# A change to a kernel

A Trainium2 kernel in raw Bass. Each change is traced through the code before it is run; then its result is given, and at the end why.

## The inputs

From the reference program:

~~~python
D_MODEL = 1024
BATCH = 1
SEQ = 512
DEPTH = 2
GRID_W = 64
CTX_LEN = 256
EPS = 1e-6
F32 = jnp.float32
N_EVEN = (DEPTH + 1) // 2
N_ODD = DEPTH // 2
SSD_HEADS = 16
SSD_HEAD_DIM = 64
SSD_INNER = SSD_HEADS * SSD_HEAD_DIM
SSD_GROUPS = 2
SSD_R = SSD_HEADS // SSD_GROUPS
SSD_STATE = 128
SSD_BC = SSD_GROUPS * SSD_STATE
SSD_CHUNK = 128
DT_MIN = 1e-3
DT_MAX = 1e-1
MLSTM_HEADS = 4
MLSTM_QK_DIM = 128
MLSTM_V_DIM = 256
MLSTM_QK = MLSTM_HEADS * MLSTM_QK_DIM
MLSTM_INNER = MLSTM_HEADS * MLSTM_V_DIM
MLSTM_CHUNK = 128
CONV_K = 3
CONV_CH = SSD_INNER + 2 * SSD_BC + 2 * MLSTM_QK
CONV_SPLITS = (SSD_INNER, SSD_BC, SSD_BC, MLSTM_QK, MLSTM_QK)
EVEN_SPLITS = (CONV_CH, SSD_INNER, MLSTM_INNER, MLSTM_INNER, 2 * SSD_HEADS, 2 * MLSTM_HEADS, 2 * MLSTM_HEADS)
EVEN_PROJ = sum(EVEN_SPLITS)
EVEN_MIX = SSD_INNER + MLSTM_INNER
ATT_HEAD_DIM = 64
SWA_HEADS = 8
SWA_KV_HEADS = 2
DENSE_HEADS = 8
DENSE_KV_HEADS = 2
WINDOW = 128
BLOCK = 128
ROPE_THETA = 10000.0
N_GROUPS = 4
~~~

The reference program's inputs, by name, type and shape:

~~~text
x: float32 [1, 512, 1024]
c: float32 [1, 1024]
ctx: float32 [1, 256, 1024]
c_ctx: float32 [1024]
ada_w: float32 [2, 1024, 6144]
ada_b: float32 [2, 6144]
norm1_w: float32 [2, 1024]
norm2_w: float32 [2, 1024]
ev_w_in: float32 [1, 1024, 5680]
ev_conv_w: float32 [1, 3, 2560]
ev_conv_b: float32 [1, 2560]
ev_dt_bias: float32 [1, 2, 16]
ev_a_log: float32 [1, 2, 16]
ev_d_skip: float32 [1, 16]
ev_ssd_norm_w: float32 [1, 1024]
ev_ig_bias: float32 [1, 2, 4]
ev_fg_bias: float32 [1, 2, 4]
ev_mlstm_norm_w: float32 [1, 1024]
ev_w_out: float32 [1, 2048, 1024]
od_w_in: float32 [1, 1024, 1536]
od_sink: float32 [1, 8]
od_q_norm_w: float32 [1, 64]
od_k_norm_w: float32 [1, 64]
od_w_out: float32 [1, 1024, 1024]
moe_w_group: float32 [2, 1024, 4]
moe_w_expert: float32 [2, 1024, 16]
moe_w_gate: float32 [2, 4, 4, 1024, 256]
moe_w_up: float32 [2, 4, 4, 1024, 256]
moe_w_down: float32 [2, 4, 4, 256, 1024]
final_norm_w: float32 [1024]
~~~

## The kernel

This version passes the check below. Parts that the changes do not touch are left out, as marked.

~~~python
from contextlib import ExitStack
import numpy as np
import concourse.bass as bass
from concourse import mybir
from concourse.alu_op_type import AluOpType as ALU
F32 = mybir.dt.float32
BF16 = mybir.dt.bfloat16
I32 = mybir.dt.int32
ACT = mybir.ActivationFunctionType
AX = mybir.AxisListType
P = 128
D = 1024
KD = D // P
DEPTH = 2
CTX, SEQ = 256, 512
TOK = CTX + SEQ
NT = TOK // P
CT = CTX // P
EPS = 1e-6
BANK = 512
SSD_HEADS, SSD_P, SSD_GROUPS, SSD_STATE = 16, 64, 2, 128
ML_HEADS, ML_QK, ML_V = 4, 128, 256
# ... lines 23 to 36 left out
        self.eng, self.sem, self.base, self.n = eng, sem, 0, 0
# ... lines 38 to 47 left out
class Kit:
    def __init__(self, nc, A, out, stack):
        self.nc, self.A, self.out, self.stack = nc, A, out, stack
        self.nsem, self.sems = 0, []
        self.consts = self.keep("consts", [P, NCONST])
        self.pcol = self.keep("pcol", [P, NCOL])
        self.mcol = self.keep("mcol", [P, 2, DEPTH, 2, KD])
        self.scale1 = self.keep("scale1", [P, 2, DEPTH, KD])
        self.ccol = self.keep("ccol", [P, KD, 32])
    def sem(self, name):
        self.nsem += 1
        self.sems.append(self.nc.alloc_semaphore(name=f"{name}_{self.nsem}"))
        return self.sems[-1]
# ... lines 61 to 68 left out
    def keep(self, name, shape, dt=F32):
        return self.stack.enter_context(self.nc.sbuf_tensor(name, shape, dt))
def phase_front(kit):
    nc, A, consts, aT = kit.nc, kit.A, kit.consts, kit.aT
    with ExitStack() as st:
        sb = lambda n, s, d=F32: st.enter_context(nc.sbuf_tensor(f"fr_{n}", s, d))
        ps = lambda n, s: st.enter_context(nc.psum_tensor(f"fr_{n}", s, F32))
        crow, csil = sb("crow", [16, P]), sb("csil", [16, P])
        prow = sb("prow", [NCOL, P])
        bias, row = sb("bias", [P, BANK]), sb("row", [P, BANK])
        w = sb("w", [P, KD, ADA_W])
        x, xn, junk = sb("x", [P, NT, D]), sb("xn", [P, NT, D]), sb("junk", [P, D])
        ss, rs = sb("ss", [P, NT]), sb("rs", [P, NT])
        ps_c, ps_m, ps_p = ps("ps_c", [P, BANK]), ps("ps_m", [P, BANK]), ps("ps_p", [P, BANK])
        ps_x = [ps(f"ps_x{j}", [P, KD, P]) for j in range(2)]
        S = lambda n: kit.sem("fr_" + n)
        c_loaded, consts_loaded, bias_cleared, bias_loaded, rows_loaded, ccol_clear = (
            S(n) for n in ("c_loaded", "consts_loaded", "bias_cleared", "bias_loaded", "rows_loaded", "ccol_clear"))
        w_loaded, x_loaded = [S(f"w_loaded{k}") for k in range(KD)], [S(f"x_loaded{T}") for T in range(NT)]
        silu_done, c_turned, ccol_ready, mod_ready, row_ready, p_turned, pcol_ready, m_turned, mcol_ready, scaled = (
            S(n) for n in ("silu_done", "c_turned", "ccol_ready", "mod_ready", "row_ready", "p_turned", "pcol_ready", "m_turned", "mcol_ready", "scaled"))
        ss_ready, rs_half, rs_ready, xn_ready, x_turned, act_out, dve_out = (
            S(n) for n in ("ss_ready", "rs_half", "rs_ready", "xn_ready", "x_turned", "act_out", "dve_out"))
# ... lines 92 to 195 left out
ADA_W = 4 * BANK
ADA_UNITS = DEPTH * 6 * D // ADA_W
def ada_slot(nc, out, ccol, k, w):
    for j in range(4):
        last = nc.tensor.matmul(out[32 * j:32 * j + 32, :], ccol[:, k, :], w[:, j * BANK:(j + 1) * BANK],
                                start=(k == 0), stop=(k == KD - 1))
# ... lines 202 to 204 left out
    for cond in range(2):
# ... lines 206 to 208 left out
    for cond in range(2):
# ... lines 210 to 230 left out
    kit.w_tail = scope.enter_context(kit.nc.sbuf_tensor("ie_w_tail", [P, KD, TAILW], F32))
    kit.w_conv = [scope.enter_context(kit.nc.sbuf_tensor(f"ie_w_conv{h}", [P, KD, 2 * P], F32)) for h in range(2)]
    kit.tail_clear, kit.tail_loaded = kit.sem("ie_tail_clear"), kit.sem("ie_tail_loaded")
    kit.w_loaded = [kit.sem(f"ie_w_loaded{h}") for h in range(2)]
    def clear_first(nc):
        nc.gpsimd.memset(kit.w_tail[:, :, :], 0.0).then_inc(kit.tail_clear, 1)
    def load_first(sp):
        sp.wait_ge(kit.tail_clear, 1)
        for at, src, n in ((0, 0, NDT), (32, NDT, NML), (64, NDT + NML, NML)):
            sp.dma_start(kit.w_tail[:, :, at:at + n], w_in[:, :, TAIL0 + src:TAIL0 + src + n]).then_inc(kit.tail_loaded, 16)
        for h in range(2):
            sp.dma_start(kit.w_conv[h][:, :, :], w_in[:, :, h * 2 * P:(h + 1) * 2 * P]).then_inc(kit.w_loaded[h], 16)
    kit.clear_first, kit.load_first = clear_first, load_first
def phase_in_even(kit):
    nc, A, consts, aT, pcol = kit.nc, kit.A, kit.consts, kit.aT, kit.pcol
# ... lines 246 to 251 left out
    GROUPS = ZBLOCKS * NT
    ADA_SLOTS = (ADA_UNITS - 1) * KD
    TB = ((0, BANK), (BANK, TOK))
    with ExitStack() as st:
        sb = lambda n, s, d=F32: st.enter_context(nc.sbuf_tensor(f"ie_{n}", s, d))
# ... lines 257 to 281 left out
        S = lambda n: kit.sem("ie_" + n)
        keep_clear, zeros_ready, y_cleared = S("keep_clear"), S("zeros_ready"), S("y_cleared")
        small_loaded, tail_ready, tail_taken = S("small_loaded"), S("tail_ready"), S("tail_taken")
        tail_loaded, w_loaded = kit.tail_loaded, kit.w_loaded
# ... lines 286 to 290 left out
        turned, tok_ready, mm_done = S("turned"), S("tok_ready"), S("mm_done")
# ... lines 292 to 316 left out
        def gates(dve, V, ch):
            TT, TS, STT, SCAN = V.tensor_tensor, V.tensor_scalar, V.scalar_tensor_tensor, V.tensor_tensor_scan
# ... lines 319 to 556 left out
        def _(act):
            with act.Fori(0, ITER) as i:
                for h in range(2):
                    for t in range(2):
                        c = i * 4 + 2 * h + t
                        act.wait_ge(u_ready, c + 1)
                        nc.scalar.activation(y[h][t][:, :], pu[t][:, 0:TOK], ACT.Identity, scale=pcol[:, bass.ds(c + (COL_W + NCH), 1)],
                                             bias=pcol[:, bass.ds(c + COL_B, 1)]).then_inc(y_begun, 1)
# ... lines 565 to 639 left out
def phase_recurrent(kit):
    nc, consts = kit.nc, kit.consts
    HD, MV = SSD_HEADS * SSD_P, ML_HEADS * ML_V
    NV1 = ML_V + 1
    feat_v = kit.feat[8:NCH, :, :].rearrange("c p t -> p c t")
    with ExitStack() as st:
        sb = lambda n, s, d=F32: st.enter_context(nc.sbuf_tensor(f"rc_{n}", s, d))
        two = lambda n, s: [sb(f"{n}{d}", s) for d in range(2)]
        ps = lambda n, s: st.enter_context(nc.psum_tensor(f"rc_{n}", s, F32))
# ... lines 649 to 664 left out
        S = lambda n: kit.sem("rc_" + n)
# ... lines 666 to 673 left out
        scores_taken, mt_ready, pt_ready, yoff_taken, yo_ready, num_taken, ho_ready, h_ready, c_ready = (
# ... lines 675 to 701 left out
        def _(pool):
# ... lines 703 to 719 left out
            def step(i, d, T, turn):
# ... lines 721 to 724 left out
                for dst, c in ((xdt, 0), (xde, 96)):
                    cols = colS[d][:, c + 16 * d:c + 16 * d + 16].unsqueeze(2).to_broadcast([P, SSD_HEADS, SSD_P])
# ... lines 727 to 743 left out
        def _(act):
            def step(i, d, T, turn):
# ... lines 746 to 763 left out
                for h in range(ML_HEADS):
                    last = nc.scalar.activation(inter[d][:, h, :], ps_n[:, h * ML_V:(h + 1) * ML_V], ACT.Copy,
                                                scale=colM[d][:, 32 + 4 * d + h:33 + 4 * d + h])
# ... lines 767 to 769 left out
        def _(pe):
            MM = nc.tensor.matmul
# ... lines 772 to 815 left out
        def _(dve):
            V = nc.vector
            TT, STT = V.tensor_tensor, V.scalar_tensor_tensor
# ... lines 819 to 881 left out
def phase_out(kit, layer, sources, w_out, K, h_out):
    nc, A, consts = kit.nc, kit.A, kit.consts
    even = layer == 0
    NG_S, NG_M = SSD_GROUPS, ML_HEADS
    W_S, W_M = D // NG_S, D // NG_M
    base_mod = layer * 6 * D
    with ExitStack() as st:
        sb = lambda n, s, d=F32: st.enter_context(nc.sbuf_tensor(f"po{layer}_{n}", s, d))
        ps = lambda n, s: st.enter_context(nc.psum_tensor(f"po{layer}_{n}", s, F32))
        w = sb("w", [P, K, D])
        gate, sc2, sh2 = ([sb(f"{n}{s}", [P, D]) for s in range(len(sources))] for n in ("gate", "sc2", "sh2"))
# ... lines 893 to 895 left out
        junk = sb("junk", [P, D])
# ... lines 897 to 905 left out
        S = lambda n: kit.sem(f"po{layer}_" + n)
        passed = S("passed")
        w_loaded, skip_loaded, rows_loaded, w_ready, s2_ready = [S(f"w_loaded{c}") for c in range(2)], S("skip_loaded"), S("rows_loaded"), S("w_ready"), S("s2_ready")
# ... lines 909 to 911 left out
        turned, yT_act, yT_dve, y_ready, gated, h_ready, sq_ready, r2_half, r2_ready, n_ready, tm_ready, t_ready = (
            S(n) for n in ("turned", "yT_act", "yT_dve", "y_ready", "gated", "h_ready", "sq_ready", "r2_half", "r2_ready", "n_ready", "tm_ready", "t_ready"))
        h_stored, t_stored = [S(f"h_stored{j}") for j in range(2)], S("t_stored")
# ... lines 915 to 921 left out
        groups, before = [], 0
        for s, (src, tile0, tiles, cond) in enumerate(sources):
# ... lines 924 to 943 left out
        def _(sp):
            if even:
                sp.dma_start(dsk[:, :], A["ev_d_skip"][0].partition_broadcast(P)).then_inc(skip_loaded, 16)
            def load(T, n, m, j, src, t, s, more):
                rows_T = bass.ds(T * P, P)
# ... lines 949 to 991 left out
        def _(act):
            ACTV = nc.scalar.activation
# ... lines 994 to 1042 left out
            if even:
                act.wait_ge(w_loaded[0], 16)
# ... lines 1045 to 1048 left out
            for n in range(count):
# ... lines 1050 to 1053 left out
                nc.scalar.copy(tT[:, half, :], ps_t[:, half, :]).then_inc(tT_ready, 1)
        @block.vector
        def _(dve):
            V = nc.vector
            TT, TS, STT = V.tensor_tensor, V.tensor_scalar, V.scalar_tensor_tensor
            ch = Chain(dve, chain_v)
            LINKS = (3 if even else 0) + 1
            def prepare(T, n):
                yrow = src_y[:, bass.ds(T, 1), :].rearrange("p a x -> p (a x)")
                if even:
# ... lines 1064 to 1070 left out
                    V.reciprocal(ss[:, 0:6], ss[:, 0:6]).then_inc(rs_half, 1)
# ... lines 1072 to 1074 left out
                    for g in range(NG_M):
                        cols = slice(g * W_M, (g + 1) * W_M)
# ... lines 1077 to 1085 left out
            def take_turned(n):
                dve.wait_ge(turned, n + 1)
                V.tensor_copy(yT[:, K // 2:K, :], ps_t[:, K // 2:K, :]).then_inc(yT_dve, 1)
            def step(T, n, m, j, src, t, s, more):
# ... lines 1090 to 1093 left out
                TT(n1[:, :], ps_y[:, :], gate[s][:, :], ALU.mult).then_inc(gated, 1)
# ... lines 1095 to 1098 left out
                dve.wait_ge(sq_ready, n + 1)
                ch(TS(s2[:, 0:1], s2[:, 0:1], 1.0 / D, EPS, ALU.mult, ALU.add))
                V.reciprocal(s2[:, 1:2], s2[:, 0:1]).then_inc(r2_half, 1)
# ... lines 1102 to 1106 left out
            if even:
                dve.wait_ge(w_loaded[1], 16)
# ... lines 1109 to 1112 left out
            for s in range(len(groups)):
                STT(sc2[s][:, :], sc2[s][:, :], 1.0, w2[:, :], ALU.add, ALU.mult).then_inc(s2_ready, 1)
# ... lines 1115 to 1119 left out
        def _(pe):
            pe.sem_inc(mix_free, 1)
            pe.sem_inc(y_taken, 1)
            def turn(n):
# ... lines 1124 to 1126 left out
                last.then_inc(turned, 1)
                pe.wait_ge(turned, n + 1)
# ... lines 1129 to 1143 left out
            else:
                for c in range(2):
                    pe.wait_ge(w_loaded[c], 16)
# ... lines 1147 to 1178 left out
def phase_route(kit, layer, tile0, N):
    nc, consts = kit.nc, kit.consts
    with ExitStack() as st:
        sb = lambda n, s, d=F32: st.enter_context(nc.sbuf_tensor(f"rt{layer}_{n}", s, d))
# ... lines 1183 to 1194 left out
        tok_i = sb("tok_i", [P, NT], I32)
        list_i, list_f = sb("list_i", [NCK, P], I32), sb("list_f", [NCK, P])
        ps_list = st.enter_context(nc.psum_tensor(f"rt{layer}_ps_list", [P, BANK], F32))
        ps_rank = st.enter_context(nc.psum_tensor(f"rt{layer}_ps_rank", [P, BANK], F32))
        ps_tot = st.enter_context(nc.psum_tensor(f"rt{layer}_ps_tot", [P, BANK], F32))
        S = lambda n: kit.sem(f"rt{layer}_" + n)
        tab_loaded, cleared, zeroed, exp_asked, exp_given, chosen, counted, placed, scattered, listed = (
            S(n) for n in ("tab_loaded", "cleared", "zeroed", "exp_asked", "exp_given", "chosen", "counted", "placed", "scattered", "listed"))
        list_ready, list_turned, chain_v = S("list_ready"), S("list_turned"), S("chain_v")
        block = st.enter_context(nc.Block())
        @block.sync
        def _(sp):
# ... lines 1207 to 1212 stand in the diff
        def _(pool):
            nc.gpsimd.memset(zero[:, :], 0).then_inc(cleared, 1)
            pool.wait_ge(placed, 1)
            pool.wait_ge(zeroed, 16)
            for n in range(N):
                for a in range(2):
                    pool.indirect_dma_start(out=kit.slot_tok, out_offset=bass.IndirectOffsetOnAxis(ap=kit.pos[:, n, a:a + 1], axis=0),
                                            in_=tok_i[:, tile0 + n:tile0 + n + 1], in_offset=None).then_inc(scattered, 16)
            pool.wait_ge(scattered, 16 * 2 * N)
        @block.scalar
        def _(act):
            act.wait_ge(exp_asked, 1)
# ... lines 1225 to 1228 left out
        def _(pe):
# ... lines 1230 to 1238 left out
            nc.tensor.transpose(ps_list[:, 0:NCK], list_f[:, :], consts[0:NCK, 0:NCK]).then_inc(list_turned, 1)
        @block.vector
        def _(dve):
            V = nc.vector
            TT, TS, STT, RED = V.tensor_tensor, V.tensor_scalar, V.scalar_tensor_tensor, V.tensor_reduce
# ... lines 1244 to 1301 left out
def phase_experts(kit, layer, N):
    nc, A, consts = kit.nc, kit.A, kit.consts
    pairs_max = (N * P * 2 + NEXP * (P - 1)) // P // 2 + 1
    with ExitStack() as st:
        sb = lambda n, s, d=F32: st.enter_context(nc.sbuf_tensor(f"ex{layer}_{n}", s, d))
        ps = lambda n, s: st.enter_context(nc.psum_tensor(f"ex{layer}_{n}", s, F32))
# ... lines 1308 to 1312 left out
        ps_x, ps_h, ps_d = ps("ps_x", [P, KD, P]), ps("ps_h", [P, BANK]), ps("ps_d", [P, D])
        S = lambda n: kit.sem(f"ex{layer}_" + n)
        passed = S("passed")
        wgu_loaded, wd_loaded, x_loaded, y_stored = ([S(f"{n}{j}") for j in range(2)] for n in ("wgu_loaded", "wd_loaded", "x_loaded", "y_stored"))
# ... lines 1317 to 1334 left out
        def _(pool):
            def gather(c, s, m):
                pool.wait_ge(x_free[s], m)
                nc.gpsimd.tensor_copy(idx[s][:, :], kit.slots_in[:, bass.ds(c, 1)]).then_inc(idx_ready, 1)
                wait_alone(pool, idx_ready, c + 1, passed)
                pool.indirect_dma_start(out=xg[s][:, :], out_offset=None, in_=kit.t,
                                        in_offset=bass.IndirectOffsetOnAxis(ap=idx[s][:, 0:1], axis=0)).then_inc(x_loaded[s], 16)
# ... lines 1342 to 1346 left out
            pool.wait_ge(x_loaded[0], n * 16 + 16)
        @block.tensor
        def _(pe):
# ... lines 1350 to 1352 left out
            def turn_x(c, s, m):
                pe.wait_ge(x_loaded[s], m * 16)
                pe.wait_ge(xT_act, c + 1)
                pe.wait_ge(xT_dve, c + 1)
                for k in range(KD):
                    last = nc.tensor.transpose(ps_x[:, k, :], xg[s][:, k * P:(k + 1) * P], consts[:, 0:P])
                last.then_inc(x_turned, 1)
# ... lines 1360 to 1391 left out
        def _(act):
# ... lines 1393 to 1396 left out
            def take_x(c, s):
                act.wait_ge(x_turned, c + 1)
                nc.scalar.copy(xT[s][:, 0:KD // 2, :], ps_x[:, 0:KD // 2, :]).then_inc(xT_act, 1)
            take_x(0, 0)
            with act.Fori(0, pairs(act)) as i:
                for s in range(2):
# ... lines 1403 to 1408 left out
                    nc.scalar.copy(y[s][:, 0:BANK], ps_d[:, 0:BANK]).then_inc(y_act, 1)
# ... lines 1410 to 1417 left out
        def _(dve):
# ... lines 1419 to 1421 left out
            def take_x(c, s):
                dve.wait_ge(x_turned, c + 1)
                V.tensor_copy(xT[s][:, KD // 2:KD, :], ps_x[:, KD // 2:KD, :]).then_inc(xT_dve, 1)
# ... lines 1425 to 1436 left out
def phase_combine(kit, layer, h_in, h_out, sources, final):
    nc, A, consts = kit.nc, kit.A, kit.consts
    with ExitStack() as st:
        sb = lambda n, s, d=F32: st.enter_context(nc.sbuf_tensor(f"cb{layer}_{n}", s, d))
        two = lambda n, s, d=F32: [sb(f"{n}{j}", s, d) for j in range(2)]
        x, ya, yb, xn = two("x", [P, D]), two("ya", [P, D]), two("yb", [P, D]), two("xn", [P, D])
        idx = two("idx", [P, 2], I32)
        ss, rs = sb("ss", [P, 2, 2]), sb("rs", [P, 2])
        junk = sb("junk", [P, D])
        gate = [sb(f"gate{s}", [P, D]) for s in range(len(sources))]
        fw = sb("fw", [P, D]) if final else None
        ps = [st.enter_context(nc.psum_tensor(f"cb{layer}_ps{j}", [P, KD, P], F32)) for j in range(2)]
        S = lambda n: kit.sem(f"cb{layer}_" + n)
        passed = S("passed")
        rows_loaded, x_loaded, y_loaded, h_stored, o_stored = S("rows_loaded"), *([S(f"{n}{j}") for j in range(2)] for n in ("x_loaded", "y_loaded", "h_stored", "o_stored"))
        x_free, idx_ready, h_ready, sq_ready, r_half, rs_ready, xn_ready, turned, act_out, dve_out, read = (
            S(n) for n in ("x_free", "idx_ready", "h_ready", "sq_ready", "r_half", "rs_ready", "xn_ready", "turned", "act_out", "dve_out", "read"))
        chain_v = S("chain_v")
        groups, before = [], 0
        for s, (tile0, tiles, cond) in enumerate(sources):
# ... lines 1457 to 1462 left out
        def tiles_of(eng, body, ch=None, links=0):
# ... lines 1464 to 1472 left out
        def _(sp):
            for tile0, pairs, cond, s, base in groups:
                sp.dma_start(gate[s][:, :], kit.mod[cond, gate_at:gate_at + D].partition_broadcast(P)).then_inc(rows_loaded, 16)
            if final:
                sp.dma_start(fw[:, :], A["final_norm_w"].partition_broadcast(P)).then_inc(rows_loaded, 16)
            def load(T, n, m, j, cond, s):
                sp.wait_ge(x_free, n + 1)
                sp.dma_start(x[j][:, :], h_in[bass.ds(T * P, P), :]).then_inc(x_loaded[j], 16)
            tiles_of(sp, load)
        @block.gpsimd
        def _(pool):
# ... lines 1484 to 1486 left out
            def step(T, n, m, j, cond, s):
                pool.wait_ge(x_free, n + 1)
                nc.gpsimd.tensor_copy(idx[j][:, :], kit.pos[:, bass.ds(n, 1), :].rearrange("p a b -> p (a b)")).then_inc(idx_ready, 1)
                wait_alone(pool, idx_ready, n + 1, passed)
                for a, dst in enumerate((ya, yb)):
                    pool.indirect_dma_start(out=dst[j][:, :], out_offset=None, in_=kit.y,
                                            in_offset=bass.IndirectOffsetOnAxis(ap=idx[j][:, a:a + 1], axis=0)).then_inc(y_loaded[j], 16)
            def finish(T, n, m, j, cond, s):
                if final:
                    pool.wait_ge(xn_ready, n + 1)
                    pool.dma_start(out_rows[bass.ds((T - first) * P, P), :], xn[j][:, :]).then_inc(o_stored[j], 16)
                    pool.wait_ge(o_stored[j], m * 16 + 16)
                else:
                    pool.wait_ge(h_ready, n + 1)
                    pool.dma_start(out_rows[bass.ds(T * P, P), :], x[j][:, :]).then_inc(h_stored[j], 16)
                    pool.wait_ge(h_stored[j], m * 16 + 16)
                    pool.wait_ge(xn_ready, n + 1)
# ... lines 1504 to 1510 left out
        def _(act):
            ACTV = nc.scalar.activation
            def step(T, n, m, j, cond, s):
                act.wait_ge(h_ready, n + 1)
                ACTV(junk[:, :], x[j][:, :], ACT.Square, accum_out=ss[:, j, 0:1]).then_inc(sq_ready, 1)
                act.wait_ge(r_half, n + 1)
                nc.scalar.sqrt(rs[:, j:j + 1], ss[:, j, 1:2]).then_inc(rs_ready, 1)
                if not final:
                    act.wait_ge(rs_ready, n + 1)
                    ACTV(xn[j][:, :], x[j][:, :], ACT.Copy, scale=rs[:, j:j + 1]).then_inc(xn_ready, 1)
                    act.wait_ge(turned, n + 1)
                    for k in range(KD // 2):
                        last = ACTV(kit.aT[:, k, bass.ds(T * P, P)], ps[j][:, k, :], ACT.Identity, scale=kit.scale1[:, cond, 1, k:k + 1],
                                    bias=kit.mcol[:, cond, 1, 0, k:k + 1])
                    last.then_inc(act_out, 1)
            tiles_of(act, step)
        @block.vector
        def _(dve):
            V = nc.vector
            TT, TS, STT = V.tensor_tensor, V.tensor_scalar, V.scalar_tensor_tensor
            ch = Chain(dve, chain_v)
            dve.wait_ge(rows_loaded, 16 * (len(groups) + (1 if final else 0)))
            def step(T, n, m, j, cond, s):
                dve.wait_ge(y_loaded[j], m * 32 + 32)
                dve.wait_ge(x_loaded[j], m * 16 + 16)
# ... lines 1536 to 1539 left out
                TT(x[j][:, :], x[j][:, :], ya[j][:, :], ALU.add).then_inc(h_ready, 1)
                dve.wait_ge(sq_ready, n + 1)
                ch(TS(ss[:, j, 0:1], ss[:, j, 0:1], 1.0 / D, EPS, ALU.mult, ALU.add))
                V.reciprocal(ss[:, j, 1:2], ss[:, j, 0:1]).then_inc(r_half, 1)
                if final:
                    dve.wait_ge(rs_ready, n + 1)
                    STT(xn[j][:, :], x[j][:, :], rs[:, j:j + 1], fw[:, :], ALU.mult, ALU.mult).then_inc(xn_ready, 1)
                else:
                    dve.wait_ge(turned, n + 1)
# ... lines 1549 to 1551 left out
                    last.then_inc(dve_out, 1)
            tiles_of(dve, step, ch, 4)
        if not final:
            @block.tensor
            def _(pe):
                def step(T, n, m, j, cond, s):
                    pe.wait_ge(xn_ready, n + 1)
                    for k in range(KD):
                        last = nc.tensor.transpose(ps[j][:, k, :], xn[j][:, k * P:(k + 1) * P], consts[:, 0:P])
                    last.then_inc(turned, 1)
                tiles_of(pe, step)
HD, HEADS, KVH = 64, 8, 2
QKV = 1536
HALF_W = 768
NR = HEADS + KVH
SCALE = HD ** -0.5
NROPE = 2 * HD // 2
def host_rope():
    rows = SEQ // 64
    row = np.repeat(np.arange(rows), 64).astype(np.float32)
    col = (np.arange(rows * 64) % 64).astype(np.float32)
# ... lines 1573 to 1595 stand in the diff
            S(n) for n in ("r_half", "rs_ready", "turned_ready", "q_turned", "k_turned", "q_taken", "k_taken"))
        chain_v = S("chain_v")
        KV, QS, QD = range(3)
# ... lines 1599 to 1623 stand in the diff
                    else:
                        at = 0 if c == QS else HALF_W
                        last = MM(ps_w[c][:, :], lhsT, w[:, k, at:at + 512], start=(k == 0), stop=(k == KD - 1))
                last.then_inc(done[c], 1)
            def turn(T):
                pe.wait_ge(turned_ready, T + 1)
                if T:
                    pe.wait_ge(k_taken, T)
                for half in range(2):
                    last = TR(ps_k[:, half, :], proj[:, T, half * HALF_W + 512:half * HALF_W + 640], consts[:, 0:P])
                last.then_inc(k_turned, 1)
                if T >= CT:
                    if T > CT:
                        pe.wait_ge(q_taken, T - CT)
                    for half in range(2):
# ... lines 1639 to 1661 stand in the diff
                if T > CT:
                    act.wait_ge(q_turned, T - CT)
                    nc.scalar.copy(qT[:, T - 1 - CT, :, :], ps_q[:, :, :]).then_inc(q_taken, 1)
            act.wait_ge(q_turned, NT - CT)
            nc.scalar.copy(qT[:, NT - 1 - CT, :, :], ps_q[:, :, :]).then_inc(q_taken, 1)
# ... lines 1667 to 1679 stand in the diff
                dve.wait_ge(taken[KV], T + 1)
                if T >= CT:
                    dve.wait_ge(taken[QD], T - CT + 1)
                    dve.wait_ge(taken[QS], T - CT + 1)
                ch(TT(sq[:, h0:NR, :], x, x, ALU.mult))
                ch(V.tensor_reduce(ss[:, 0, h0:NR], sq[:, h0:NR, :], AX.X, ALU.add))
                ch(TS(ss[:, 0, h0:NR], ss[:, 0, h0:NR], 1.0 / HD, EPS, ALU.mult, ALU.add))
                V.reciprocal(ss[:, 1, h0:NR], ss[:, 0, h0:NR]).then_inc(r_half, 1)
                if T:
                    take_k(T - 1)
                dve.wait_ge(rs_ready, T + 1)
                ch(TT(x, x, rs[:, h0:NR].unsqueeze(2).to_broadcast([P, n, HD]), ALU.mult))
                last = TT(x, x, wn[:, h0:NR, :], ALU.mult)
                if T >= CT:
                    ch(last)
                    t = T - CT
                    pairs = proj[:, T, :].rearrange("p (a n) -> p a n", a=2)[:, :, 0:NR * HD].rearrange("p a (h x two) -> p a h x two", h=NR, two=2)
                    x1, x2 = pairs[:, :, :, :, 0], pairs[:, :, :, :, 1]
                    cs, sn = (rope[:, t, c * 32:c * 32 + 32].unsqueeze(1).to_broadcast([P, NR, 32]) for c in range(2))
                    for half in range(2):
                        for dst, src, tab in ((t1, x1, cs), (t2, x2, sn), (t3, x1, sn), (t4, x2, cs)):
                            last = TT(dst[:, half], src[:, half], tab, ALU.mult)
                    ch(last)
                    ks = slice(HEADS, NR)
                    TT(x1[:, :, ks], t1[:, :, ks], t2[:, :, ks], ALU.subtract)
                    TT(x2[:, :, ks], t3[:, :, ks], t4[:, :, ks], ALU.add)
                    if t:
                        dve.wait_ge(q_turned, t)
                    for half in range(2):
                        for two, (a, b), op in ((0, (t1, t2), ALU.subtract), (1, (t3, t4), ALU.add)):
                            dst = qrot[:, half].rearrange("p j (u x two) -> p u j x two", u=2, two=2)[:, :, :, :, two]
# ... lines 1711 to 1716 stand in the diff
    NQ = NT - CT
    GROUPS = [(kind, j) for kind in range(2) for j in range(4)]
    NG = len(GROUPS)
    KEYS = (CTX + 3 * P, TOK)
    BANKS = (0, 1, 2, 0)
    with ExitStack() as st:
        sb = lambda n, s, d=F32: st.enter_context(nc.sbuf_tensor(f"at_{n}", s, d))
        ps = lambda n, s: st.enter_context(nc.psum_tensor(f"at_{n}", s, F32))
        mask = sb("mask", [P, NQ, KEYS[0]])
        qs, kwin = sb("qs", [P, NG, P]), sb("kwin", [P, 3 * P])
        sc = [[sb(f"sc{b}{u}", [P, TOK]) for u in range(2)] for b in range(2)]
        pT = [[sb(f"pT{b}{u}", [P, TOK]) for u in range(2)] for b in range(2)]
        sink, sink8 = sb("sink", [P, 2, 4]), sb("sink8", [P, 2, 4])
        mx, neg, rsum, es, rec = (sb(n, [P, 2, 2]) for n in ("mx", "neg", "rsum", "es", "rec"))
        ps_s = [ps(f"ps_s{u}", [P, 2 * BANK]) for u in range(2)]
        ps_t = [ps(f"ps_t{b}", [P, BANK]) for b in range(3)]
        ps_o = ps("ps_o", [P, BANK])
        S = lambda n: kit.sem("at_" + n)
# ... lines 1735 to 1744 left out
        def _(sp):
            sp.dma_start(sink[:, :, :].rearrange("p u j -> p (u j)"), A["od_sink"].rearrange("a h -> (a h)").partition_broadcast(P)).then_inc(sink_loaded, 16)
        @block.gpsimd
        def _(pool):
# ... lines 1749 to 1757 left out
            with pool.Fori(0, NQ) as i:
                pool.wait_ge(q_used, i + 1)
                G.tensor_copy(kwin[:, :], kT[:, 0, bass.ds(i * P + P, 3 * P)])
                G.tensor_copy(qs[:, :, :].rearrange("p g q -> p (g q)"), qT[:, bass.ds(i, 1), :, :].rearrange("p a g q -> p (a g q)")).then_inc(q_ready, 1)
        @block.tensor
        def _(pe):
            MM, TR = nc.tensor.matmul, nc.tensor.transpose
# ... lines 1765 to 1781 left out
            def weigh(i, g):
                kind, j = GROUPS[g]
                n = i * NG + g
                for u in range(2):
                    pe.wait_ge(p_ready, n * 2 + u + 3)
                    for h in range(2):
                        at = (g * 4 + u * 2 + h) % 4
# ... lines 1789 to 1814 left out
        def _(act):
# ... lines 1816 to 1818 left out
            ACTV = nc.scalar.activation
            def soften(i, g):
# ... lines 1821 to 1823 left out
                for u in range(2):
# ... lines 1825 to 1827 left out
                    ACTV(sc[b][u][:, 0:KEYS[kind]], src[:, 0:KEYS[kind]], ACT.Exp, scale=SCALE, bias=neg[:, b, u:u + 1],
                         accum_out=rsum[:, b, u:u + 1]).then_inc(p_ready, 1)
            def copy(i, g):
                n = i * NG + g
                for u in range(2):
                    act.wait_ge(t_ready, n * 4 + u * 2 + 1)
                    bank = BANKS[u * 2]
                    nc.scalar.copy(pT[g % 2][u][:, 0:3 * P], ps_t[bank][:, 0:3 * P]).then_inc(t_act, 1)
# ... lines 1836 to 1842 left out
        def _(dve):
            V = nc.vector
            TT, TS = V.tensor_tensor, V.tensor_scalar
# ... lines 1846 to 1851 left out
            def largest(i, g, u):
# ... lines 1853 to 1860 left out
                if u == 1:
                    if kind == 0:
                        ch(TT(mx[:, b, :], mx[:, b, :], sink8[:, :, j], ALU.max))
                    TS(neg[:, b, :], mx[:, b, :], -SCALE, None, ALU.mult).then_inc(neg_ready, 1)
            def copy(i, g, u):
                kind, j = GROUPS[g]
                n = i * NG + g
                dve.wait_ge(t_ready, n * 4 + u * 2 + 2)
                w = len(tiles(kind, 1)) * P
                V.tensor_copy(pT[g % 2][u][:, 3 * P:3 * P + w], ps_t[BANKS[u * 2 + 1]][:, 0:w]).then_inc(t_dve, 1)
            def normalise(i, g):
# ... lines 1872 to 1877 left out
                at = kind * 512
                dst = kit.yacc[:, bass.ds(i + CT, 1), at:at + 512].rearrange("p a (u j x) -> p (a u) j x", u=2, j=4)[:, :, j, :]
                TT(dst, ps_o[:, 0:2 * HD].rearrange("p (u x) -> p u x", u=2), rec[:, b, :].unsqueeze(2).to_broadcast([P, 2, HD]), ALU.mult).then_inc(o_taken, 1)
# ... lines 1881 to 1891 left out
def program(nc, A, out):
    with ExitStack() as stack:
        kit = Kit(nc, A, out, stack)
        kit.mod = kit.dram("mod", [2, DEPTH * 6 * D])
        kit.feat, kit.tokc, kit.zvo = kit.dram("feat", [NCH, P, TOK]), kit.dram("tokc", [TOK, CONV_CH]), kit.dram("zvo", [TOK, ZVO])
        kit.ac_rows, kit.M_rows = kit.dram("ac_rows", [NDT, TOK]), kit.dram("M_rows", [NML, TOK])
        kit.cd_rows, kit.sd_rows = kit.dram("cd_rows", [NDT, NT]), kit.dram("sd_rows", [NML, NT])
        kit.h_mid, kit.h_next, kit.t = (kit.dram(n, [TOK, D]) for n in ("h_mid", "h_next", "t"))
        kit.y, kit.slot_tok = kit.dram("y", [MAXCH * P, D]), kit.dram("slot_tok", [NCK * P, 1], I32)
        kit.logits, kit.wts = kit.keep("logits", [P, NT, 20]), kit.keep("wts", [P, NT, 2])
        kit.pos, kit.plan = kit.keep("pos", [P, NT, 2], I32), kit.keep("plan", [P, NCK + 1], I32)
        kit.slots_in = kit.keep("slots_in", [P, NCK], I32)
        def hold(scope, name, shape):
            return scope.enter_context(nc.sbuf_tensor(name, shape, F32))
        with ExitStack() as scope:
            kit.tokS, kit.tokM = hold(scope, "tokS", [P, NT, P]), hold(scope, "tokM", [P, NT, P])
            with ExitStack() as inner:
                kit.aT = hold(inner, "aT_even", [P, KD, TOK])
                begin_in_even(kit, inner)
                phase_front(kit)
                phase_in_even(kit)
            kit.recycle()
            kit.yacc, kit.hacc = hold(scope, "yacc_even", [P, NT + 1, D]), hold(scope, "hacc", [P, NT + 1, D])
            phase_recurrent(kit)
# ... lines 1916 to 1930 stand in the diff
        phase_route(kit, 1, CT, NT - CT)
        phase_experts(kit, 1, NT - CT)
        phase_combine(kit, 1, kit.h_mid, None, [(CT, NT - CT, 0)], True)
_INS = ["x", "c", "ctx", "c_ctx", "ada_w", "ada_b", "norm1_w", "norm2_w", "ev_w_in", "ev_conv_w", "ev_conv_b", "ev_dt_bias",
        "ev_a_log", "ev_d_skip", "ev_ssd_norm_w", "ev_ig_bias", "ev_fg_bias", "ev_mlstm_norm_w", "ev_w_out", "od_w_in", "od_sink",
        "od_q_norm_w", "od_k_norm_w", "od_w_out", "moe_w_group", "moe_w_expert", "moe_w_gate", "moe_w_up", "moe_w_down", "final_norm_w"]
def kernel(**inputs):
    import numpy as _np
    import concourse.bacc as _bacc
    from concourse import mybir as _mybir
    from concourse.bass_utils import run_bass_kernel_spmd as _run
    nc = _bacc.Bacc("TRN2", target_bir_lowering=False, num_devices=1)
    arrays, A = {}, {}
    tables = {"consts": host_consts(), "route": host_route(), "rope": host_rope()}
    for name in _INS + list(tables):
        a = tables[name] if name in tables else _np.ascontiguousarray(inputs[name])
        arrays[f"in_{name}_dram"] = a
        A[name] = nc.dram_tensor(f"in_{name}_dram", a.shape, _mybir.dt.from_np(a.dtype), kind="ExternalInput").ap()
# ... lines 1949 to 1952 left out
~~~

## The check

Each version is built for the chip and then run in the instruction-level simulator with its race detector on. The run must end, and the outputs must be finite and agree with the reference within bounds. A version can fail by a data race, a semaphore race, a deadlock, NaN or inf, wrong values, a read of memory that it has not written, or a refusal by the build. The simulator fills memory that was never written with NaN and refuses most reads of bytes that still belong to an earlier tile.

## Change 1, to the kernel above

~~~diff
--- before.py
+++ after.py
@@ -1207,6 +1207,8 @@
             sp.dma_start(tab[:, :], kit.A["route"]).then_inc(tab_loaded, 16)
             sp.wait_ge(cleared, 1)
             sp.dma_start(kit.slot_tok.rearrange("(p c) o -> p (c o)", p=P), zero[:, :]).then_inc(zeroed, 16)
+            if layer == 0:
+                kit.load_odd(sp)
             sp.wait_ge(scattered, 16 * 2 * N)
             sp.dma_start(list_i[:, :], kit.slot_tok.rearrange("(c p) o -> c (p o)", p=P)).then_inc(listed, 16)
         @block.gpsimd
@@ -1573,23 +1575,52 @@
     inv = (np.float32(10000.0) ** (-np.arange(0, 32, 2, dtype=np.float32) / np.float32(32))).astype(np.float32)
     ang = np.concatenate([row[:, None] * inv, col[:, None] * inv], axis=-1).astype(np.float32)
     return np.concatenate([np.cos(ang), np.sin(ang)], axis=-1).astype(np.float32)
+def begin_in_odd(kit, scope):
+    nc, A = kit.nc, kit.A
+    sb = lambda n, s: scope.enter_context(nc.sbuf_tensor(f"io_{n}", s, F32))
+    kit.od_w = sb("w", [P, KD, QKV])
+    kit.wn, kit.rope = sb("wn", [P, NR, HD]), sb("rope", [P, NT - CT, NROPE])
+    kit.cx, kit.cgate = [sb(f"x{j}", [P, D]) for j in range(3)], [sb(f"gate{s}", [P, D]) for s in range(2)]
+    S = lambda n: kit.sem("io_" + n)
+    kit.od_loaded, kit.small_loaded, kit.gate_loaded = [S(f"od_loaded{c}") for c in range(3)], S("small_loaded"), S("gate_loaded")
+    kit.cx_loaded = [S(f"cx_loaded{j}") for j in range(3)]
+    w_view = A["od_w_in"][0].rearrange("(k p) n -> p k n", p=P)
+    def load_first(sp):
+        for s, cond in ((0, 1), (1, 0)):
+            sp.dma_start(kit.cgate[s][:, :], kit.mod[cond, 5 * D:6 * D].partition_broadcast(P)).then_inc(kit.gate_loaded, 16)
+        for n in range(3):
+            sp.dma_start(kit.cx[n][:, :], kit.h_mid[n * P:(n + 1) * P, :]).then_inc(kit.cx_loaded[n], 16)
+        for c, cols in ((0, (512, 768)), (0, (1280, 1536)), (1, (0, 512)), (2, (768, 1280))):
+            sp.dma_start(kit.od_w[:, :, cols[0]:cols[1]], w_view[:, :, cols[0]:cols[1]]).then_inc(kit.od_loaded[c], 16)
+        sp.dma_start(kit.rope[:, :, :], A["rope"].rearrange("(t p) c -> p t c", p=P)).then_inc(kit.small_loaded, 16)
+        sp.dma_start(kit.wn[:, 0:HEADS, :], A["od_q_norm_w"].rearrange("a d -> (a d)").partition_broadcast(P).unsqueeze(1).to_broadcast([P, HEADS, HD])).then_inc(kit.small_loaded, 16)
+        sp.dma_start(kit.wn[:, HEADS:NR, :], A["od_k_norm_w"].rearrange("a d -> (a d)").partition_broadcast(P).unsqueeze(1).to_broadcast([P, KVH, HD])).then_inc(kit.small_loaded, 16)
+    kit.load_odd = load_first
 def phase_in_odd(kit):
-    nc, A, consts, aT, proj, qT, kT = kit.nc, kit.A, kit.consts, kit.aT, kit.proj, kit.qT, kit.kT
+    nc, A, consts, proj, qT, kT = kit.nc, kit.A, kit.consts, kit.proj, kit.qT, kit.kT
+    w, wn, rope, x, gate = kit.od_w, kit.wn, kit.rope, kit.cx, kit.cgate
+    RING = len(x)
     with ExitStack() as st:
         sb = lambda n, s, d=F32: st.enter_context(nc.sbuf_tensor(f"io_{n}", s, d))
         ps = lambda n, s: st.enter_context(nc.psum_tensor(f"io_{n}", s, F32))
-        w = sb("w", [P, KD, QKV])
-        wn = sb("wn", [P, NR, HD])
-        rope = sb("rope", [P, NT - CT, NROPE])
+        ya, yb = ([sb(f"{n}{j}", [P, D]) for j in range(RING)] for n in ("ya", "yb"))
+        xn = yb
+        junk = sb("junk", [P, D])
+        aT = [sb(f"aT{j}", [P, KD, P]) for j in range(2)]
+        css, crs = sb("css", [P, RING, 2]), sb("crs", [P, RING])
         sq, t1, t2 = sb("sq", [P, NR, HD]), sb("t1", [P, 2, NR, HD // 2]), sb("t2", [P, 2, NR, HD // 2])
         t3, t4 = sb("t3", [P, 2, NR, HD // 2]), sb("t4", [P, 2, NR, HD // 2])
         qrot = sb("qrot", [P, 2, 4, P])
         ss, rs = sb("ss", [P, 2, NR]), sb("rs", [P, NR])
+        ps_x = ps("ps_x", [P, KD, P])
         ps_w = [ps(f"ps_w{c}", [P, BANK]) for c in range(3)]
         ps_q = ps("ps_q", [P, 2 * 4, P])
         ps_k = ps("ps_k", [P, 2, P])
         S = lambda n: kit.sem("io_" + n)
-        w_loaded, small_loaded, spare_ready = [S(f"w_loaded{c}") for c in range(3)], S("small_loaded"), S("spare_ready")
+        y_loaded, x_loaded, w_loaded = [S(f"y_loaded{j}") for j in range(RING)], kit.cx_loaded, kit.od_loaded
+        h_stored = [S(f"h_stored{n}") for n in range(NT)]
+        first_scaled, summed, h_ready, sq_ready, rc_half, rc_ready, xn_ready, turned, act_out, dve_out = (
+            S(n) for n in ("first_scaled", "summed", "h_ready", "sq_ready", "rc_half", "rc_ready", "xn_ready", "turned", "act_out", "dve_out"))
         done = [S(f"done{c}") for c in range(3)]
         taken = [S(f"taken{c}") for c in range(3)]
         r_half, rs_ready, turned_ready, q_turned, k_turned, q_taken, k_taken = (
@@ -1599,25 +1630,56 @@
         block = st.enter_context(nc.Block())
         @block.sync
         def _(sp):
-            wv = A["od_w_in"][0].rearrange("(k p) n -> p k n", p=P)
-            for c, cols in ((KV, (512, 768)), (KV, (1280, 1536)), (QS, (0, 512)), (QD, (768, 1280))):
-                sp.dma_start(w[:, :, cols[0]:cols[1]], wv[:, :, cols[0]:cols[1]]).then_inc(w_loaded[c], 16)
-            sp.dma_start(rope[:, :, :], A["rope"].rearrange("(t p) c -> p t c", p=P)).then_inc(small_loaded, 16)
-            sp.dma_start(wn[:, 0:HEADS, :], A["od_q_norm_w"].rearrange("a d -> (a d)").partition_broadcast(P).unsqueeze(1).to_broadcast([P, HEADS, HD])).then_inc(small_loaded, 16)
-            sp.dma_start(wn[:, HEADS:NR, :], A["od_k_norm_w"].rearrange("a d -> (a d)").partition_broadcast(P).unsqueeze(1).to_broadcast([P, KVH, HD])).then_inc(small_loaded, 16)
+            for n in range(NT):
+                rows_T = slice(n * P, (n + 1) * P)
+                if n >= RING:
+                    sp.wait_ge(xn_ready, n - RING + 1)
+                    if n - RING >= CT:
+                        sp.wait_ge(h_stored[n - RING], 16)
+                    sp.dma_start(x[n % RING][:, :], kit.h_mid[rows_T, :]).then_inc(x_loaded[n % RING], 16)
         @block.gpsimd
         def _(pool):
+            def gather(n):
+                j = n % RING
+                if n >= RING:
+                    pool.wait_ge(turned, n - RING + 1)
+                    pool.wait_ge(summed, (n - RING + 1) * 2)
+                for a, dst in enumerate((ya, yb)):
+                    pool.indirect_dma_start(out=dst[j][:, :], out_offset=None, in_=kit.y,
+                                            in_offset=bass.IndirectOffsetOnAxis(ap=kit.pos[:, n, a:a + 1], axis=0)).then_inc(y_loaded[j], 16)
+            for n in range(RING):
+                gather(n)
             nc.gpsimd.memset(proj[:, NT, :], 0.0)
             nc.gpsimd.memset(kT[:, :, NT * P:(NT + 1) * P], 0.0)
+            for n in range(NT):
+                if n >= CT:
+                    pool.wait_ge(h_ready, n + 1)
+                    pool.dma_start(kit.h_next[n * P:(n + 1) * P, :], x[n % RING][:, :]).then_inc(h_stored[n], 16)
+                if n + RING < NT:
+                    gather(n + RING)
+            for n in range(CT, NT):
+                pool.wait_ge(h_stored[n], 16)
         @block.tensor
         def _(pe):
             MM, TR = nc.tensor.matmul, nc.tensor.transpose
+            def turn_x(n):
+                pe.wait_ge(xn_ready, n + 1)
+                if n:
+                    pe.wait_ge(act_out, n)
+                    pe.wait_ge(dve_out, n)
+                for k in range(KD):
+                    last = TR(ps_x[:, k, :], xn[n % RING][:, k * P:(k + 1) * P], consts[:, 0:P])
+                last.then_inc(turned, 1)
             def product(c, T, n):
-                pe.wait_ge(w_loaded[c], 32 if c == KV else 16)
+                if n == 0:
+                    pe.wait_ge(w_loaded[c], 32 if c == KV else 16)
+                if c == KV:
+                    pe.wait_ge(act_out, T + 1)
+                    pe.wait_ge(dve_out, T + 1)
                 if n:
                     pe.wait_ge(taken[c], n)
                 for k in range(KD):
-                    lhsT = aT[:, k, T * P:(T + 1) * P]
+                    lhsT = aT[T % 2][:, k, :]
                     if c == KV:
                         last = MM(ps_w[c][:, :].rearrange("p (a n) -> p a n", a=2), lhsT,
                                   w[:, k, :].rearrange("p (a n) -> p a n", a=2)[:, :, 512:768], start=(k == 0), stop=(k == KD - 1))
@@ -1639,23 +1701,56 @@
                         for j in range(4):
                             last = TR(ps_q[:, half * 4 + j, :], qrot[:, half, j, :], consts[:, 0:P])
                     last.then_inc(q_turned, 1)
+            turn_x(0)
             for T in range(NT):
                 product(KV, T, T)
                 if T >= CT:
                     product(QS, T, T - CT)
+                if T + 1 < NT:
+                    turn_x(T + 1)
+                if T >= CT:
                     product(QD, T, T - CT)
                 if T:
                     turn(T - 1)
             turn(NT - 1)
         @block.scalar
         def _(act):
+            ACTV = nc.scalar.activation
+            def norm(n):
+                j = n % RING
+                act.wait_ge(y_loaded[j], n // RING * 32 + 32)
+                ACTV(ya[j][:, :], ya[j][:, :], ACT.Copy, scale=kit.wts[:, n, 0:1]).then_inc(first_scaled, 1)
+                act.wait_ge(h_ready, n + 1)
+                if n:
+                    act.wait_ge(sq_ready, n)
+                ACTV(junk[:, :], x[j][:, :], ACT.Square, accum_out=css[:, j, 0:1]).then_inc(sq_ready, 1)
+                act.wait_ge(rc_half, n + 1)
+                nc.scalar.sqrt(crs[:, j:j + 1], css[:, j, 1:2]).then_inc(rc_ready, 1)
+                act.wait_ge(rc_ready, n + 1)
+                ACTV(xn[j][:, :], x[j][:, :], ACT.Copy, scale=crs[:, j:j + 1]).then_inc(xn_ready, 1)
+            def take_x(n):
+                cond = 1 if n < CT else 0
+                act.wait_ge(turned, n + 1)
+                for k in range(KD // 2):
+                    last = ACTV(aT[n % 2][:, k, :], ps_x[:, k, :], ACT.Identity, scale=kit.scale1[:, cond, 1, k:k + 1],
+                                bias=kit.mcol[:, cond, 1, 0, k:k + 1])
+                last.then_inc(act_out, 1)
+            norm(0)
+            norm(1)
+            take_x(0)
             for T in range(NT):
+                if T + 2 < NT:
+                    norm(T + 2)
                 act.wait_ge(done[KV], T + 1)
                 nc.scalar.copy(proj[:, T, :].rearrange("p (a n) -> p a n", a=2)[:, :, 512:768], ps_w[KV][:, :].rearrange("p (a n) -> p a n", a=2)).then_inc(taken[KV], 1)
                 if T >= CT:
-                    for c, at in ((QS, 0), (QD, HALF_W)):
-                        act.wait_ge(done[c], T - CT + 1)
-                        nc.scalar.copy(proj[:, T, at:at + 512], ps_w[c][:, :]).then_inc(taken[c], 1)
+                    act.wait_ge(done[QS], T - CT + 1)
+                    nc.scalar.copy(proj[:, T, 0:512], ps_w[QS][:, :]).then_inc(taken[QS], 1)
+                if T + 1 < NT:
+                    take_x(T + 1)
+                if T >= CT:
+                    act.wait_ge(done[QD], T - CT + 1)
+                    nc.scalar.copy(proj[:, T, HALF_W:HALF_W + 512], ps_w[QD][:, :]).then_inc(taken[QD], 1)
                 act.wait_ge(r_half, T + 1)
                 h0 = 0 if T >= CT else HEADS
                 nc.scalar.sqrt(rs[:, h0:NR], ss[:, 1, h0:NR]).then_inc(rs_ready, 1)
@@ -1667,13 +1762,33 @@
         @block.vector
         def _(dve):
             V = nc.vector
-            TT, TS = V.tensor_tensor, V.tensor_scalar
+            TT, TS, STT = V.tensor_tensor, V.tensor_scalar, V.scalar_tensor_tensor
             ch = Chain(dve, chain_v)
-            dve.wait_ge(small_loaded, 48)
+            dve.wait_ge(kit.gate_loaded, 32)
+            def norm(n):
+                j, s = n % RING, 0 if n < CT else 1
+                dve.wait_ge(y_loaded[j], n // RING * 32 + 32)
+                dve.wait_ge(first_scaled, n + 1)
+                STT(ya[j][:, :], yb[j][:, :], kit.wts[:, n, 1:2], ya[j][:, :], ALU.mult, ALU.add).then_inc(summed, 1)
+                dve.wait_ge(summed, n * 2 + 1)
+                TT(ya[j][:, :], ya[j][:, :], gate[s][:, :], ALU.mult).then_inc(summed, 1)
+                dve.wait_ge(summed, n * 2 + 2)
+                dve.wait_ge(x_loaded[j], n // RING * 16 + 16)
+                TT(x[j][:, :], x[j][:, :], ya[j][:, :], ALU.add).then_inc(h_ready, 1)
+                dve.wait_ge(sq_ready, n + 1)
+                ch(TS(css[:, j, 0:1], css[:, j, 0:1], 1.0 / D, EPS, ALU.mult, ALU.add))
+                V.reciprocal(css[:, j, 1:2], css[:, j, 0:1]).then_inc(rc_half, 1)
+            def take_x(n):
+                cond = 1 if n < CT else 0
+                dve.wait_ge(turned, n + 1)
+                for k in range(KD // 2, KD):
+                    last = TS(aT[n % 2][:, k, :], ps_x[:, k, :], kit.scale1[:, cond, 1, k:k + 1],
+                              kit.mcol[:, cond, 1, 0, k:k + 1], ALU.mult, ALU.add)
+                last.then_inc(dve_out, 1)
             def take_k(T):
                 dve.wait_ge(k_turned, T + 1)
                 V.tensor_copy(kT[:, :, T * P:(T + 1) * P], ps_k[:, :, :]).then_inc(k_taken, 1)
-            for T in range(NT):
+            def rotate(T):
                 h0 = 0 if T >= CT else HEADS
                 n = NR - h0
                 x = proj[:, T, HALF_W:HALF_W + NR * HD].rearrange("p (h x) -> p h x", x=HD)[:, h0:NR, :]
@@ -1711,6 +1826,16 @@
                             a, b = (z[:, half, 0:HEADS].rearrange("p (u j) x -> p u j x", u=2) for z in (a, b))
                             last = TT(dst, a, b, op)
                 last.then_inc(turned_ready, 1)
+            norm(0)
+            norm(1)
+            take_x(0)
+            dve.wait_ge(kit.small_loaded, 48)
+            for T in range(NT):
+                if T + 2 < NT:
+                    norm(T + 2)
+                if T + 1 < NT:
+                    take_x(T + 1)
+                rotate(T)
             take_k(NT - 1)
 def phase_attention(kit):
     nc, A, consts, proj, qT, kT = kit.nc, kit.A, kit.consts, kit.proj, kit.qT, kit.kT
@@ -1916,15 +2041,13 @@
             phase_out(kit, 0, [(A["ctx"][0], 0, CT, 1), (A["x"][0], CT, NT - CT, 0)], A["ev_w_out"][0], 2 * KD, kit.h_mid)
         kit.recycle()
         with ExitStack() as scope:
-            kit.yacc = hold(scope, "yacc_odd", [P, NT, D])
+            begin_in_odd(kit, scope)
+            kit.yacc = kit.od_w[:, :, :].rearrange("p k n -> p (k n)")[:, 0:NT * D].rearrange("p (t d) -> p t d", d=D)
+            phase_route(kit, 0, 0, NT)
+            phase_experts(kit, 0, NT)
             with ExitStack() as inner:
                 kit.proj, kit.qT, kit.kT = (hold(inner, n, s) for n, s in (("proj", [P, NT + 1, QKV]), ("qT", [P, NT - CT, KD, P]), ("kT", [P, 2, (NT + 1) * P])))
-                with ExitStack() as innermost:
-                    kit.aT = hold(innermost, "aT_odd", [P, KD, TOK])
-                    phase_route(kit, 0, 0, NT)
-                    phase_experts(kit, 0, NT)
-                    phase_combine(kit, 0, kit.h_mid, kit.h_next, [(0, CT, 1), (CT, NT - CT, 0)], False)
-                    phase_in_odd(kit)
+                phase_in_odd(kit)
                 phase_attention(kit)
             phase_out(kit, 1, [(kit.h_next[CTX:TOK, :], CT, NT - CT, 0)], A["od_w_out"][0], KD, kit.h_mid)
         kit.recycle()
~~~

### Trace

1. The diff, in order.
 - `phase_route`: SP calls `kit.load_odd` for layer 0 between the zeroing DMA and the scatter wait.
 - `begin_in_odd`: new buffers `io_w`, `wn`, `rope`, `x0..2`, `gate0..1`; semaphores `od_loaded`, `small_loaded`, `gate_loaded`, `cx_loaded`.
 - `phase_in_odd` buffers: three-slot `ya`, `yb` (= `xn`), `junk`, two-slot `aT`, `css`, `crs`, and `ps_x`.
 - SP: loads of `x` tiles 3..5. Pool: gathers and `h_next` stores.
 - PE: `turn_x`, and `product` reads `aT[T % 2]`.
 - ACT and DVE: `norm`, `take_x`; the DVE loop body becomes `rotate`.
 - `program`: `phase_combine` for layer 0 goes, and `yacc` becomes a view of `od_w`.

2. Space. The early set is 49152+2560+1024+12288+8192 = 73216 B. While route and experts run it replaces 24576+66560+24576 = 115712 B, so those phases shrink. In `phase_in_odd`: 73216+66560 (proj, qT, kT) +24576+4096+8192+36+17016 = 193692 B, against about 185464 B before. The usable size is about 212992 B. `NCONST` is left out, so the full total cannot be formed; the other visible residents are about 3 KB, leaving some 16 KB for `consts`. PSUM: `ps_x` 2 banks, `ps_w` 3, `ps_q` 2, `ps_k` half a bank. That makes 8 banks, the number per partition the Trainium skill's PSUM page gives.

3. Are the early loads reading finished data? `kit.h_mid` comes from `phase_out` 0 and `kit.mod` from the first phases; both blocks end before `phase_route`. The closing waits of `phase_out` are left out. Destinations are allocated in the outer scope, so experts cannot share them. Waits: KV needs 32 on `od_loaded[0]` (two DMAs), `small_loaded` 48 (three), `gate_loaded` 32 (two). Each is the full total, as the DMA page of the Trainium skill demands.

4. Ring for `ya`/`yb`. `gather(3)` overwrites slot 0 after `turned` ≥ 1 and `summed` ≥ 2. Question: the last reader of `ya` is `TT(x, x, ya)`, which signals `h_ready`, not `summed`; is it covered? `turned` 1 needs PE's `xn_ready` 1, which ACT gives only after `h_ready` 1. So the reader has finished. `yb` is read by the STT and then rewritten as `xn` by ACT, after `h_ready`; its last reader is the transpose, whose completion is `turned`. Both slots are free when the gather goes.
 Counts: tile 0 waits 32 on `y_loaded[0]`, tile 3 waits 64, tile 5 waits 64 on slot 2. Both waiters of 32 have passed before `gather(3)` is issued, since ACT's `first_scaled` and DVE's `summed` precede it.

5. Ring for `x`. SP at n=3 waits `xn_ready` 1, at n=4 `xn_ready` 2, at n=5 `xn_ready` 3 plus `h_stored[2]` 16. ACT's Square and Copy are the compute readers left; only tiles ≥ CT=2 are stored, so tiles 0 and 1 need no store wait. DVE waits 16 for n<3 and 32 after. Final stores 2..5 are each waited by Pool.

6. Statistics within and between engines. `STT`, gate multiply and add are separated by DVE waits on `summed` 2n+1 and 2n+2, so no same-engine read is bare. `css`: ACT accumulates, DVE waits `sq_ready`, scales under `ch`, then reciprocal signals `rc_half`, which ACT awaits. `crs` is awaited by ACT through `rc_ready`. Reuse of `css` and `crs` at n+3: ACT's Square waits `h_ready` n+4, behind the `x` load that waited `xn_ready` n+1. `junk` is guarded by `sq_ready` ≥ n. No pair is left loose.

7. `aT` and `ps_x`. `take_x(T+1)` rewrites the slot of T-1, last read by QD(T-1). It waits `turned` T+2, whose transposes PE issues after QD(T-1); the tensor page states that matmuls complete in program order. ACT has also awaited `done[QD]`, and DVE `taken[QD]`, during T-1. For the context tiles `done[KV]`/`taken[KV]` serve. `ps_x`: ACT reads blocks 0..3 (first bank), DVE 4..7 (second); PE rewrites only after `act_out` n and `dve_out` n. No bank is met by two engines at once.

8. Does the new order cycle?
 - T=0: ACT and DVE finish norm 0 and 1, PE turns 0, both take 0. Norm 2 needs `cx2` and `y` slot 2, already asked for. PE runs KV0, then `turn_x(1)`; ACT copies KV0, takes 1, then waits `r_half` 1; DVE takes 1, then `rotate(0)` supplies it. ACT's `rs_ready` lets DVE finish.
 - T=1: norm 3 needs `gather(3)` (`turned` 1) and SP's load (`xn_ready` 1), both past. PE runs KV1, `turn_x(2)`, `turn(0)`; `rotate(1)` gets `k_turned` 1.
 - T=2: PE runs KV, QS, `turn_x(3)`, QD, `turn(1)`; ACT takes KV, QS, `take_x(3)`, QD in the same order.
 - T=3: norm 5 needs `gather(5)`, which Pool issues after `h_ready` 3 and `turned` 3, and SP's `h_stored[2]`, both earlier.
 - T=5: no norm, no take; `turn(5)` needs `k_taken` 5, given inside `rotate(5)`, before its `turned_ready`. It drains.

9. Values and names. Norm's arithmetic is w0·y0+w1·y1, times gate, plus x, mean square with EPS, reciprocal, square root. Gate slot 0 holds cond 1 for context, matching the removed groups; modulation uses layer index 1 as combine did. `h_next` rows below CTX are no longer written, but `phase_out` 1 takes only `h_next[CTX:TOK]`. Inside `rotate`, `x` and `n` become locals, so norm still sees the ring. `spare_ready` had no use in the printed body. `kit.aT` has no printed later reader.

10. `yacc` as a view: `od_w` has 12288 elements per partition and the view takes 6144. It is written in attention, after the block holding PE's last read of `w`. Dynamic slices of a view occur already with `kit.h_next[CTX:TOK, :]`. Operands are legal: GpSimd touches no PSUM, and each DVE instruction has at most one PSUM tensor.

11. Weighing. No step leaves an unordered access or a cycle. The riskiest new access is the gather over `ya`, closed by `pool.wait_ge(turned, n - RING + 1)`. The residual doubts are the unseen `NCONST` and the ends of left-out phases. The forecast is a pass.

Verdict before the run: it passes the check (chance of passing: 83 in 100).

### Result

The version passed the check. It also gave the right result on a Trainium2 chip.

## Why change 1 passed

A near version failed with a semaphore race:

~~~text
SemaphoreRace: Pool (I-5235) increments semaphore 156:io_h_stored_236 from 16 to 32 and is not ordered after SP (I-5185)'s wait for it >= 16, which can be met by Pool (I-5225) (incremented it to 16) and also by this update: on hardware the wait may pass after either.
~~~

From that version to this one:

~~~diff
--- before.py
+++ after.py
@@ -1619,6 +1619,7 @@
         S = lambda n: kit.sem("io_" + n)
         y_loaded, x_loaded, w_loaded = [S(f"y_loaded{j}") for j in range(RING)], kit.cx_loaded, kit.od_loaded
-        first_scaled, summed, h_ready, h_stored, sq_ready, rc_half, rc_ready, xn_ready, turned, act_out, dve_out = (
-            S(n) for n in ("first_scaled", "summed", "h_ready", "h_stored", "sq_ready", "rc_half", "rc_ready", "xn_ready", "turned", "act_out", "dve_out"))
+        h_stored = [S(f"h_stored{n}") for n in range(NT)]
+        first_scaled, summed, h_ready, sq_ready, rc_half, rc_ready, xn_ready, turned, act_out, dve_out = (
+            S(n) for n in ("first_scaled", "summed", "h_ready", "sq_ready", "rc_half", "rc_ready", "xn_ready", "turned", "act_out", "dve_out"))
         done = [S(f"done{c}") for c in range(3)]
         taken = [S(f"taken{c}") for c in range(3)]
@@ -1634,7 +1635,6 @@
                 if n >= RING:
                     sp.wait_ge(xn_ready, n - RING + 1)
-                    stored = max(n - RING + 1 - CT, 0)
-                    if stored:
-                        sp.wait_ge(h_stored, stored * 16)
+                    if n - RING >= CT:
+                        sp.wait_ge(h_stored[n - RING], 16)
                     sp.dma_start(x[n % RING][:, :], kit.h_mid[rows_T, :]).then_inc(x_loaded[n % RING], 16)
         @block.gpsimd
@@ -1655,8 +1655,9 @@
                 if n >= CT:
                     pool.wait_ge(h_ready, n + 1)
-                    pool.dma_start(kit.h_next[n * P:(n + 1) * P, :], x[n % RING][:, :]).then_inc(h_stored, 16)
+                    pool.dma_start(kit.h_next[n * P:(n + 1) * P, :], x[n % RING][:, :]).then_inc(h_stored[n], 16)
                 if n + RING < NT:
                     gather(n + RING)
-            pool.wait_ge(h_stored, (NT - CT) * 16)
+            for n in range(CT, NT):
+                pool.wait_ge(h_stored[n], 16)
         @block.tensor
         def _(pe):
~~~

The place most easily broken is the reuse of `x[2]`. Pool stores tile 2 from it, and SP reloads it with tile 5. SP's `sp.wait_ge(h_stored[n - RING], 16)`, at n=5, waits on `h_stored[2]`, which only tile 2's store increments.

In the near version all four stores raised one `h_stored`. There `stored = max(n - RING + 1 - CT, 0)` is 0 for n=3 and n=4 and 1 for n=5, so the only SP wait was for 16. Pool's next store, tile 3, waits for `h_ready` 4, behind `gather(5)`'s waits on `turned` and `summed` in Pool's queue, and nothing orders it after that SP wait or after the completion of tile 2's store, which that wait counts. The message names Pool I-5225 (to 16), Pool I-5235 (16 to 32) and SP's wait I-5185. These are likely the stores of tiles 2 and 3 and the n=5 wait.

The deciding rule is in the message and on the Trainium skill's DMA page. A DMA's increment of 16 arrives as separate +1s, so two DMAs in flight on one semaphore can fill a count before the first has landed. On a chip tile 5's load could then overwrite `x[2]` while tile 2's store still read it (not run). Pool's closing loop now waits each of tiles 2 to 5 for 16.

The trace in hindsight. Step 5 decided it: it matched SP's n=5 wait with `h_stored[2]` 16 and noted that tiles 0 and 1 need no store wait. It did not state why each store has its own semaphore, which is the point the near version got wrong; step 11 named the gather over `ya` as riskiest instead. Step 2 could not form the space total because `NCONST` is left out, and step 3 rested on the unprinted closing waits of `phase_out`. The pass settles for the build that the space fits, and gives no sign of trouble in the early loads of `h_mid`.

To carry over. When a change adds DMAs whose completion another queue awaits before reusing a buffer, check whether a later DMA on the same semaphore can be in flight both before that wait has passed and before the DMAs it counts have completed; if so, a partial count from it can satisfy the wait.
